# Two-layer transformer trunk with memory, band and stick-breaking attention

A Trainium2 kernel in Tile, and a series of changes to it. Each change is traced through the code, then its result is given.

Weight pieces of 128 x 1024 are streamed in a fixed list: `prepare()` loads `raw` on the SP queue, rounds it to `hi` on ScalarE and forms `lo` on VectorE, and `weights()` hands the pieces out in that order. `tokens_major` and `features_major` run the split products on TensorE into `acc` banks of `ps_mm`, and a callback evacuates the banks. Attention heads, norms and statistics are Python generators that `slot()` advances one step after each weight piece, so their instructions are interleaved with the projections in program order. They use `ps_s`, `ps_t` and `ps_y`, and the SBUF pools `wide`, `nar`, `tiny` and `grp`. All semaphores come from the recorded reads and writes of tiles, and a tile waits for its slot at its first write.

## The inputs

The reference program's inputs, by name, type and shape:

~~~text
x: float32 [1, 256, 2048]
mem: float32 [1, 256, 2048]
norm_attn: float32 [2, 2048]
norm_mem: float32 [2, 2048]
norm_mlp: float32 [2, 2048]
w_in_a: float32 [1, 2048, 5120]
qk_gain_a: float32 [1, 2, 128]
rel_bias: float32 [1, 513, 12]
norm_kv: float32 [2048]
w_kv_shared: float32 [2048, 3072]
w_q_b: float32 [1, 2048, 2048]
w_mem_kv: float32 [2, 2048, 1024]
qk_gain_mem: float32 [2, 2, 128]
w_o: float32 [2, 2048, 2048]
w_mlp_in: float32 [2, 2048, 8192]
w_mlp_out: float32 [2, 8192, 2048]
~~~

## The kernel

This version passes the check below.

~~~python
from collections import deque
from contextlib import ExitStack
import concourse.bass as bass
import concourse.tile as tile
from concourse import mybir
from concourse.masks import make_identity
from concourse._compat import with_exitstack
F32 = mybir.dt.float32
F32R = mybir.dt.float32r
AF = mybir.ActivationFunctionType
ALU = mybir.AluOpType
AX = mybir.AxisListType
PSUM = bass.MemoryType.PSUM
P = 128
D = 2048
T = 256
KT = D // P
NH = 12
NM = 4
HD = 128
FF = 8192
NCH = FF // D
EPS = 1e-6
QSCALE = HD ** -0.5
MASKED = -3.0e38
REL = 513
G_ATTN0, G_ATTN1, G_MEM0, G_MEM1, G_MLP0, G_MLP1, G_KV = (16 * i for i in range(7))
G_QK = 7 * 16
N_SMALL = G_QK + 6
WO_ORDER = [12, 13, 14, 15] + list(range(12))
AHEAD = 3
@with_exitstack
def trunk(
    ctx: ExitStack,
    tc: tile.TileContext,
    x_t: bass.AP,
    mem_t: bass.AP,
    small: bass.AP,
    rel: bass.AP,
    w_in: bass.AP,
    w_mem: bass.AP,
    w_kv_v: bass.AP,
    w_kv_k: bass.AP,
    w_q: bass.AP,
    w_qm: bass.AP,
    w_o: bass.AP,
    w_up: bass.AP,
    w_down: bass.AP,
    out: bass.AP,
):
    nc = tc.nc
    const = ctx.enter_context(tc.tile_pool(name="const", bufs=1))
    raws = ctx.enter_context(tc.tile_pool(name="raws", bufs=5))
    his = ctx.enter_context(tc.tile_pool(name="his", bufs=4))
    los = ctx.enter_context(tc.tile_pool(name="los", bufs=4))
    acts = ctx.enter_context(tc.tile_pool(name="acts", bufs=2))
    grp = ctx.enter_context(tc.tile_pool(name="grp", bufs=13))
    wide = ctx.enter_context(tc.tile_pool(name="wide", bufs=8))
    nar = ctx.enter_context(tc.tile_pool(name="nar", bufs=6))
    tiny = ctx.enter_context(tc.tile_pool(name="tiny", bufs=4))
    ps_mm = ctx.enter_context(tc.tile_pool(name="ps_mm", bufs=4, space=PSUM))
    ps_s = ctx.enter_context(tc.tile_pool(name="ps_s", bufs=2, space=PSUM))
    ps_t = ctx.enter_context(tc.tile_pool(name="ps_t", bufs=1, space=PSUM))
    ps_y = ctx.enter_context(tc.tile_pool(name="ps_y", bufs=1, space=PSUM))
    sm = const.tile([P, N_SMALL], F32, name="sm")
    nc.scalar.dma_start(sm[:], small)
    ident = const.tile([P, P], F32, name="ident")
    make_identity(nc, ident[:])
    ones = const.tile([P, P], F32, name="ones")
    nc.gpsimd.memset(ones[:], 1.0)
    neg_ones = const.tile([P, P], F32, name="neg_ones")
    nc.gpsimd.memset(neg_ones[:], -1.0)
    neg_tri = const.tile([P, P], F32, name="neg_tri")
    nc.gpsimd.affine_select(
        out=neg_tri[:], in_=neg_ones[:], pattern=[[-1, P]], compare_op=ALU.is_ge,
        fill=0.0, base=0, channel_multiplier=1,
    )
    neg_half = const.tile([P, 4], F32, name="neg_half")
    nc.gpsimd.memset(neg_half[:], -0.5)
    stream = []
    prepared = deque()
    state = {"next": 0}
    def prepare():
        i = state["next"]
        if i >= len(stream):
            return
        state["next"] = i + 1
        raw = raws.tile([P, 1024], F32, name=f"raw{i}", tag="raw")
        nc.sync.dma_start(raw[:], stream[i])
        hi = his.tile([P, 1024], F32R, name=f"hi{i}", tag="hi")
        nc.scalar.copy(hi[:], raw[:])
        lo = los.tile([P, 1024], F32R, name=f"lo{i}", tag="lo")
        nc.vector.tensor_tensor(lo[:], raw[:], hi[:].bitcast(F32), op=ALU.subtract)
        prepared.append((hi, lo))
    def weights():
        while len(prepared) < AHEAD + 1 and state["next"] < len(stream):
            prepare()
        return prepared.popleft()
    waiting = deque()
    active = []
    clock = {"slot": 0, "last": -99}
    def start_side(g):
        active.append(g)
    def queue_side(g, gap):
        waiting.append((g, gap, clock["slot"] + 5))
    def slot():
        clock["slot"] += 1
        if waiting and clock["slot"] >= max(clock["last"] + waiting[0][1], waiting[0][2]):
            active.append(waiting.popleft()[0])
            clock["last"] = clock["slot"]
        for g in list(active):
            try:
                next(g)
            except StopIteration:
                active.remove(g)
    def finish_side():
        while waiting or active:
            slot()
    def mm(o, lhs, rhs, start, stop):
        nc.tensor.matmul(o, lhs, rhs, start=start, stop=stop)
    def tokens_major(act, evacuate):
        banks = [ps_mm.tile([P, 512], F32, name="acc", tag="acc") for _ in range(2)]
        for half in range(8):
            hi, lo = weights()
            for k2 in range(2):
                kt = 2 * half + k2
                h512 = hi[:, k2 * 512 : (k2 + 1) * 512]
                l512 = lo[:, k2 * 512 : (k2 + 1) * 512]
                for m in range(2):
                    a_hi = act[:, kt, m * P : (m + 1) * P]
                    a_lo = act[:, kt, T + m * P : T + (m + 1) * P]
                    mm(banks[m][:], a_hi, h512, kt == 0, False)
                    mm(banks[m][:], a_hi, l512, False, False)
                    mm(banks[m][:], a_lo, h512, False, kt == KT - 1)
            if half == 7:
                evacuate(banks)
            slot()
    def half_unit(bank, act, order, first, last):
        hi, lo = weights()
        for k8 in range(8):
            kt = order[k8]
            w = slice(k8 * P, (k8 + 1) * P)
            mm(bank[:], hi[:, w], act[:, kt, :], first and k8 == 0, False)
            mm(bank[:, T:], lo[:, w], act[:, kt, :T], False, last and k8 == 7)
    def features_major(act, evacuate, order=tuple(range(KT))):
        bank = ps_mm.tile([P, 512], F32, name="acc", tag="acc")
        half_unit(bank, act, order[:8], True, False)
        slot()
        half_unit(bank, act, order[8:], False, True)
        evacuate(bank)
        slot()
    def low_part(bank):
        low = nar.tile([P, T], F32, name="low", tag="nar")
        nc.scalar.copy(low[:], bank[:, T:])
        return low
    def split_scaled(dst, kt, src, gain):
        nc.scalar.activation(dst[:, kt, :T], src, AF.Copy, scale=sm[:, gain + kt : gain + kt + 1])
        nc.vector.scalar_tensor_tensor(
            out=dst[:, kt, T:], in0=src, scalar=sm[:, gain + kt : gain + kt + 1],
            in1=dst[:, kt, :T].bitcast(F32), op0=ALU.mult, op1=ALU.subtract,
        )
    def split_psum(dst, kt, src):
        nc.scalar.copy(dst[:, kt, :T], src)
        nc.vector.tensor_tensor(
            dst[:, kt, T:], src, dst[:, kt, :T].bitcast(F32), op=ALU.subtract
        )
    def add_square(acc, src, first):
        if first:
            nc.gpsimd.tensor_tensor(acc[:], src, src, op=ALU.mult)
        else:
            sq = nar.tile([P, T], F32, name="sq", tag="nar")
            nc.gpsimd.tensor_tensor(sq[:], src, src, op=ALU.mult)
            nc.gpsimd.tensor_tensor(acc[:], acc[:], sq[:], op=ALU.add)
    def square_sum(name):
        return const.tile([P, T], F32, name=name, tag="sqsum", bufs=2)
    def token_stats(acc, name):
        ps = ps_y.tile([P, 512], F32, name="stat", tag="y")
        for m in range(2):
            mm(ps[:, 2 * m : 2 * m + 2], acc[:, m * P : (m + 1) * P], ones[:, 0:2], True, True)
        ms = const.tile([P, 4], F32, name=f"ms_{name}")
        nc.vector.tensor_scalar(
            ms[:], ps[:, 0:4], 1.0 / D, EPS, op0=ALU.mult, op1=ALU.add
        )
        r = const.tile([P, 4], F32, name=f"r_{name}")
        nc.gpsimd.tensor_tensor(r[:], ms[:], neg_half[:], op=ALU.pow)
        eps_ms = const.tile([P, 4], F32, name=f"em_{name}")
        nc.vector.tensor_scalar_mul(eps_ms[:], ms[:], EPS)
        return r, eps_ms
    def spread(r, scale, name):
        ps = ps_y.tile([P, 512], F32, name="spread", tag="y")
        for m in range(2):
            dg = nar.tile([P, P], F32, name="dg", tag="nar")
            nc.vector.tensor_scalar_mul(dg[:], ident[:], r[:, 2 * m : 2 * m + 1])
            mm(ps[:, m * P : (m + 1) * P], ones[:], dg[:], True, True)
        rb = const.tile([P, T], F32, name=f"rb_{name}")
        nc.vector.tensor_copy(rb[:], ps[:, :T])
        rbs = const.tile([P, T], F32, name=f"rbs_{name}")
        nc.vector.tensor_scalar_mul(rbs[:], rb[:], scale)
        return rb, rbs
    def inverse_square(acc, name):
        ps = ps_y.tile([P, 512], F32, name="inv", tag="y")
        mm(ps[:, :T], ones[:], acc[:], True, True)
        r2 = const.tile([P, T], F32, name=f"r2_{name}", tag="r2")
        nc.vector.tensor_scalar(r2[:], ps[:, :T], 1.0 / D, EPS, op0=ALU.mult, op1=ALU.add)
        nc.vector.reciprocal(r2[:], r2[:])
        return r2
    def normed_heads(banks, eps_ms, gain, dst):
        def half(m):
            sq = wide.tile([P, 512], F32, name="sqw", tag="wide")
            nc.scalar.activation(sq[:], banks[m][:], AF.Square)
            ss = tiny.tile([P, 4], F32, name="ss", tag="ss")
            nc.vector.tensor_reduce(
                ss[:], sq[:].rearrange("p (h d) -> p h d", d=HD), AX.X, ALU.add
            )
            ms = tiny.tile([P, 4], F32, name="msq", tag="msq")
            nc.vector.tensor_scalar(
                ms[:], ss[:], 1.0 / HD, eps_ms[:, 2 * m : 2 * m + 1], op0=ALU.mult, op1=ALU.add
            )
            s = tiny.tile([P, 4], F32, name="sroot", tag="sroot")
            nc.gpsimd.tensor_tensor(s[:], ms[:], neg_half[:], op=ALU.pow)
            qn = wide.tile([P, 512], F32, name="qn", tag="wide")
            nc.vector.tensor_tensor(
                qn[:].rearrange("p (h d) -> p h d", d=HD),
                banks[m][:].rearrange("p (h d) -> p h d", d=HD),
                s[:].unsqueeze(2).to_broadcast([P, 4, HD]),
                op=ALU.mult,
            )
            return qn
        def side():
            qns = [half(0), half(1)]
            yield
            yield
            for m in range(2):
                yield
                tp = ps_t.tile([P, 512], F32, name="tp", tag="t")
                for j in range(4):
                    nc.tensor.transpose(
                        tp[:, j * P : (j + 1) * P], qns[m][:, j * P : (j + 1) * P], ident[:]
                    )
                nc.scalar.activation(
                    dst.rearrange("p (h t) -> p h t", t=T)[:, :, m * P : (m + 1) * P],
                    tp[:].rearrange("p (h t) -> p h t", t=P),
                    AF.Copy,
                    scale=gain,
                )
        g = side()
        next(g)
        start_side(g)
    def value_heads(banks, r, dst):
        for m in range(2):
            nc.scalar.activation(
                dst[:, m * 512 : (m + 1) * 512], banks[m][:], AF.Copy,
                scale=r[:, 2 * m : 2 * m + 1],
            )
    def heads4(name):
        return grp.tile([P, 1024], F32, name=name, tag="g4")
    def soft_tail(p, spans, rs, vt, j, y, head):
        for m, (lo, hi) in enumerate(spans):
            nc.vector.tensor_scalar_mul(p[:, lo:hi], p[:, lo:hi], rs[:, m : m + 1])
        n = spans[-1][1]
        tp = None
        blocks = []
        for m, (lo, hi) in enumerate(spans):
            for k in range((hi - lo) // P):
                blocks.append((k, m, lo + k * P))
        blocks.sort()
        yield
        tp = ps_t.tile([P, 512], F32, name="tp", tag="t")
        for i, (k, m, c) in enumerate(blocks):
            nc.tensor.transpose(tp[:, i * P : (i + 1) * P], p[:, c : c + P], ident[:])
        pt = wide.tile([P, 512], F32, name="pt", tag="wide")
        nc.scalar.copy(pt[:, :n], tp[:, :n])
        yield
        yp = ps_y.tile([P, 512], F32, name="yp", tag="y")
        n0 = sum(1 for b in blocks if b[0] == 0) * P
        v0 = vt[:, j * HD : (j + 1) * HD]
        v1 = vt[:, 512 + j * HD : 512 + (j + 1) * HD]
        mm(yp[:, :T], v0, pt[:, :n0], True, False)
        mm(yp[:, T - (n - n0) : T], v1, pt[:, n0:n], False, True)
        split_psum(y, head, yp[:, :T])
    def mem_head(qm, km, vm, j, y):
        s = ps_s.tile([P, 512], F32, name="s", tag="s")
        k = km[:, j * T : (j + 1) * T]
        for m in range(2):
            q = qm[:, j * T + m * P : j * T + (m + 1) * P]
            mm(s[:, m * T : (m + 1) * T], q, k, True, True)
        nmax = tiny.tile([P, 2], F32, name="nmax", tag="nmax")
        nc.vector.tensor_reduce(
            nmax[:], s[:].rearrange("p (m k) -> p m k", k=T), AX.X, ALU.max, negate=True
        )
        p = wide.tile([P, 512], F32, name="p", tag="wide")
        sums = tiny.tile([P, 2], F32, name="sums", tag="sums")
        for m in range(2):
            nc.scalar.activation(
                p[:, m * T : (m + 1) * T], s[:, m * T : (m + 1) * T], AF.Exp,
                bias=nmax[:, m : m + 1], accum_out=sums[:, m : m + 1],
            )
        rs = tiny.tile([P, 2], F32, name="rs", tag="rs")
        nc.vector.reciprocal(rs[:], sums[:])
        yield
        yield from soft_tail(p, [(0, T), (T, 2 * T)], rs, vm, j, y, NH + j)
    def band_head(qt, kt_, vt, j, head, y):
        bias = nar.tile([P, T], F32, name="bias", tag="bias", bufs=2)
        nc.sync.dma_start(
            bias[:],
            bass.AP(tensor=rel.tensor, offset=rel.offset + head * REL + 129, ap=[[1, P], [1, T]]),
        )
        nc.gpsimd.memset(bias[0:64, 0:64], MASKED)
        yield
        yield
        s = ps_s.tile([P, 512], F32, name="s", tag="s")
        q0 = qt[:, j * T : j * T + P]
        q1 = qt[:, j * T + P : (j + 1) * T]
        mm(s[:, 0:P], q0, kt_[:, j * T : j * T + P], True, True)
        mm(s[:, P : P + T], q1, kt_[:, j * T : (j + 1) * T], True, True)
        ns = wide.tile([P, 512], F32, name="ns", tag="wide")
        nmax = tiny.tile([P, 2], F32, name="nmax", tag="nmax")
        for m, (lo, hi) in enumerate([(0, P), (P, P + T)]):
            n = hi - lo
            nc.vector.tensor_tensor_reduce(
                out=ns[:, lo:hi], in0=s[:, lo:hi], in1=bias[:, n - 1 :: -1] if n < T else bias[:, ::-1],
                scale=-1.0, scalar=-MASKED, op0=ALU.add, op1=ALU.min,
                accum_out=nmax[:, m : m + 1],
            )
        p = ns
        sums = tiny.tile([P, 2], F32, name="sums", tag="sums")
        for m, (lo, hi) in enumerate([(0, P), (P, P + T)]):
            nc.scalar.activation(
                p[:, lo:hi], ns[:, lo:hi], AF.Exp, bias=nmax[:, m : m + 1], scale=-1.0,
                accum_out=sums[:, m : m + 1],
            )
        rs = tiny.tile([P, 2], F32, name="rs", tag="rs")
        nc.vector.reciprocal(rs[:], sums[:])
        yield
        yield from soft_tail(p, [(0, P), (P, P + T)], rs, vt, j, y, head)
    def strict(t):
        v = t.rearrange("p (b t) -> p b t", t=P)[:, 0:3:2, :]
        nc.gpsimd.affine_select(
            out=v, in_=v, pattern=[[0, 2], [1, P]], compare_op=ALU.is_gt, fill=0.0, base=0,
            channel_multiplier=-1,
        )
    def stick_head(q, kt_, vt, j, head, y):
        N = T + P
        z = ps_s.tile([P, 512], F32, name="z", tag="s")
        def zmm(o, lhs, rhs, start, stop):
            nc.tensor.matmul(o, lhs, rhs, start=start, stop=stop, skip_group_check=True)
        k0 = kt_[:, j * T : j * T + P]
        k1 = kt_[:, j * T + P : (j + 1) * T]
        zmm(z[:, :T], k0, q[:], True, False)
        zmm(z[:, T:N], k1, q[:, P:], False, True)
        e = wide.tile([P, 512], F32, name="e", tag="wide")
        nc.scalar.activation(e[:, :N], z[:, :N], AF.Abs)
        nc.scalar.activation(e[:, :N], e[:, :N], AF.Exp, scale=-1.0)
        nc.scalar.activation(e[:, :N], e[:, :N], AF.Ln, bias=1.0)
        sp = wide.tile([P, 512], F32, name="sp", tag="wide")
        nc.vector.scalar_tensor_tensor(
            out=sp[:, :N], in0=z[:, :N], scalar=0.0, in1=e[:, :N], op0=ALU.max, op1=ALU.add
        )
        strict(sp[:, :N])
        yield
        yield
        zmm(z[:, :T], neg_tri[:], sp[:, :T], False, False)
        zmm(z[:, P:T], neg_ones[:], sp[:, T:N], False, False)
        zmm(z[:, T:N], neg_tri[:], sp[:, T:N], False, True)
        a = wide.tile([P, 512], F32, name="a", tag="wide")
        nc.scalar.activation(a[:, :N], z[:, :N], AF.Exp)
        strict(a[:, :N])
        yield
        yield
        yp = ps_y.tile([P, 512], F32, name="yp", tag="y")
        mm(yp[:, :T], vt[:, j * HD : (j + 1) * HD], a[:, :T], True, False)
        mm(yp[:, P:T], vt[:, 512 + j * HD : 512 + (j + 1) * HD], a[:, T:N], False, True)
        split_psum(y, head, yp[:, :T])
    def new_act(name):
        return acts.tile([P, KT, 2 * T], F32R, name=name, tag="act")
    def load_tokens(src, name):
        chunks = []
        for c in range(4):
            t = heads4(f"{name}{c}")
            nc.scalar.dma_start(t[:], src[c])
            chunks.append(t)
        return lambda kt: chunks[kt // 4][:, (kt % 4) * T : (kt % 4 + 1) * T]
    def wide_group(w):
        stream.extend(w[h] for h in range(8))
    for l in range(2):
        for g in range(2):
            wide_group(w_mem[l, g])
    wide_group(w_in[9])
    for i in range(3):
        for part in (2, 0, 1):
            wide_group(w_in[3 * part + i])
    def wo_stream(l):
        first = [0, 1, 2]
        for h in range(2):
            for o in first:
                stream.append(w_o[l, o, h])
        for o in range(3, KT):
            for h in range(2):
                stream.append(w_o[l, o, h])
    def mlp_stream(l):
        for c in range(NCH):
            for f in range(KT):
                for h in range(2):
                    stream.append(w_up[l, c * KT + f, h])
            for o in range(KT):
                for h in range(2):
                    stream.append(w_down[l, o, 2 * c + h])
    wo_stream(0)
    mlp_stream(0)
    for g in range(3):
        wide_group(w_kv_v[g])
    for h in range(NH):
        for u in range(2):
            stream.append(w_kv_k[h, u])
    wide_group(w_qm[0])
    for h in range(NH):
        for u in range(2):
            stream.append(w_q[h, u])
    wo_stream(1)
    mlp_stream(1)
    mem = load_tokens(mem_t, "memc")
    for _ in range(2):
        prepare()
    mg0 = new_act("mg0")
    mem_sq = square_sum("mem_sq")
    for kt in range(KT):
        split_scaled(mg0, kt, mem(kt), G_MEM0)
        if kt == 3:
            prepare()
            prepare()
        add_square(mem_sq, mem(kt), kt == 0)
    xs = load_tokens(x_t, "xc")
    mg1 = new_act("mg1")
    x_sq = square_sum("x_sq")
    def spaced(fn, n, per):
        for i in range(0, n, per):
            for k in range(i, min(i + per, n)):
                fn(k)
            yield
    start_side(spaced(lambda kt: split_scaled(mg1, kt, mem(kt), G_MEM1), KT, 1))
    start_side(spaced(lambda kt: add_square(x_sq, xs(kt), kt == 0), KT, 1))
    mstat = {}
    def mem_stat_side():
        for _ in range(5):
            yield
        mstat["r"], mstat["em"] = token_stats(mem_sq, "mem")
    start_side(mem_stat_side())
    km, vm = [], []
    xg = None
    for l, mg in enumerate((mg0, mg1)):
        if l == 1:
            xg = new_act("xg")
            start_side(spaced(lambda kt: split_scaled(xg, kt, xs(kt), G_ATTN0), KT, 2))
        k_, v_ = heads4(f"km{l}"), heads4(f"vm{l}")
        g = G_QK + 2 * (1 + l) + 1
        tokens_major(
            mg, lambda b, k_=k_, g=g: normed_heads(b, mstat["em"], sm[:, g : g + 1], k_[:])
        )
        tokens_major(mg, lambda b, v_=v_: value_heads(b, mstat["r"], v_))
        km.append(k_)
        vm.append(v_)
    gq = const.tile([P, 3], F32, name="gq")
    for i in range(3):
        nc.vector.tensor_scalar_mul(
            gq[:, i : i + 1], sm[:, G_QK + 2 * i : G_QK + 2 * i + 1], QSCALE
        )
    def out_proj(l, y, resid, done):
        def evac(o, bank):
            low = low_part(bank)
            r = resid(o)
            low2 = nar.tile([P, T], F32, name="low2", tag="nar")
            nc.gpsimd.tensor_tensor(low2[:], low[:], r, op=ALU.add)
            nc.vector.tensor_tensor(r, bank[:, :T], low2[:], op=ALU.add)
            done(o)
        banks = []
        for o in range(3):
            bank = ps_mm.tile([P, 512], F32, name="acc", tag="acc")
            half_unit(bank, y, WO_ORDER[:8], True, False)
            banks.append(bank)
            slot()
        finish_side()
        for o in range(3):
            half_unit(banks[o], y, WO_ORDER[8:], False, True)
            evac(o, banks[o])
            slot()
        for o in range(3, KT):
            features_major(y, lambda b, o=o: evac(o, b), WO_ORDER)
    def mlp(l, xg_, sq, h, done):
        r2 = inverse_square(sq, f"mlp{l}")
        for c in range(NCH):
            hid = new_act(f"hid{l}_{c}")
            def up(f, bank):
                low = low_part(bank)
                t = nar.tile([P, T], F32, name="up", tag="nar")
                nc.vector.tensor_tensor(t[:], bank[:, :T], low[:], op=ALU.add)
                a = nar.tile([P, T], F32, name="upsq", tag="nar")
                nc.vector.scalar_tensor_tensor(
                    out=a[:], in0=t[:], scalar=0.0, in1=t[:], op0=ALU.max, op1=ALU.mult
                )
                nc.scalar.copy(hid[:, f, :T], a[:])
                nc.gpsimd.tensor_tensor(
                    hid[:, f, T:], a[:], hid[:, f, :T].bitcast(F32), op=ALU.subtract
                )
            for f in range(KT):
                features_major(xg_, lambda b, f=f: up(f, b))
            def down(o, bank):
                low = low_part(bank)
                t = nar.tile([P, T], F32, name="dn", tag="nar")
                nc.vector.tensor_tensor(t[:], bank[:, :T], low[:], op=ALU.add)
                nc.gpsimd.tensor_tensor(t[:], t[:], r2[:], op=ALU.mult)
                nc.gpsimd.tensor_tensor(h(o), h(o), t[:], op=ALU.add)
                if c == NCH - 1:
                    done(o)
            for o in range(KT):
                features_major(hid, lambda b, o=o: down(o, b))
    def x_stat_side():
        yield
        mstat["xr"], mstat["xem"] = token_stats(x_sq, "x")
    start_side(x_stat_side())
    qm = heads4("qm0")
    tokens_major(xg, lambda b: normed_heads(b, mstat["xem"], gq[:, 1:2], qm[:]))
    y = new_act("y0")
    for j in range(NM):
        queue_side(mem_head(qm, km[0], vm[0], j, y), 4)
    for i in range(3):
        v_, q_, k_ = heads4(f"v{i}"), heads4(f"q{i}"), heads4(f"k{i}")
        tokens_major(xg, lambda b: value_heads(b, mstat["xr"], v_))
        tokens_major(xg, lambda b: normed_heads(b, mstat["xem"], gq[:, 0:1], q_[:]))
        tokens_major(
            xg, lambda b: normed_heads(b, mstat["xem"], sm[:, G_QK + 1 : G_QK + 2], k_[:])
        )
        for j in range(4):
            queue_side(band_head(q_, k_, v_, j, 4 * i + j, y), 4 if i < 2 else 1)
    def stored(src, name):
        return load_tokens(src, name)
    h = stored(x_t, "h")
    mg = {}
    def after_attn(l, gain):
        mg["xg"] = new_act(f"mlpx{l}")
        mg["sq"] = square_sum(f"mlpsq{l}")
        def done(o):
            split_scaled(mg["xg"], o, h(o), gain)
            add_square(mg["sq"], h(o), o == 0)
        return done
    out_proj(0, y, h, after_attn(0, G_MLP0))
    kvx = {}
    def to_b(o):
        if o == 0:
            kvx["xg"] = new_act("kvx")
            kvx["sq"] = square_sum("kvsq")
        split_scaled(kvx["xg"], o, h(o), G_KV)
        add_square(kvx["sq"], h(o), o == 0)
    mlp(0, mg["xg"], mg["sq"], h, to_b)
    qx = new_act("qx")
    start_side(spaced(lambda kt: split_scaled(qx, kt, h(kt), G_ATTN1), KT, 1))
    bst = {}
    def b_stat_side():
        yield
        yield
        yield
        bst["r"], bst["em"] = token_stats(kvx["sq"], "b")
        yield
        yield
        bst["rb"], bst["rbs"] = spread(bst["r"], QSCALE, "b")
    start_side(b_stat_side())
    vb, kb = [], []
    for g in range(3):
        v_ = heads4(f"vb{g}")
        tokens_major(kvx["xg"], lambda b: value_heads(b, bst["r"], v_))
        vb.append(v_)
    def scaled(bank, dst, rb):
        low = low_part(bank)
        t = nar.tile([P, T], F32, name="sc", tag="nar")
        nc.vector.tensor_tensor(t[:], bank[:, :T], low[:], op=ALU.add)
        nc.gpsimd.tensor_tensor(dst, t[:], rb[:], op=ALU.mult)
    for g in range(3):
        kb.append(heads4(f"kb{g}"))
    for hd in range(NH):
        dst = kb[hd // 4][:, (hd % 4) * T : (hd % 4 + 1) * T]
        features_major(kvx["xg"], lambda b: scaled(b, dst, bst["rb"]))
    qm = heads4("qm1")
    tokens_major(qx, lambda b: normed_heads(b, bst["em"], gq[:, 2:3], qm[:]))
    y = new_act("y1")
    def delayed(g, n):
        for _ in range(n):
            yield
        yield from g
    for hd in range(NH):
        q = nar.tile([P, T], F32, name=f"qb{hd}", tag="qb", bufs=3)
        features_major(qx, lambda b: scaled(b, q[:], bst["rbs"]))
        start_side(delayed(stick_head(q, kb[hd // 4], vb[hd // 4], hd % 4, hd, y), 1))
        if hd in (2, 4, 6, 8):
            j = hd // 2 - 1
            start_side(mem_head(qm, km[1], vm[1], j, y))
    out_proj(1, y, h, after_attn(1, G_MLP1))
    def store(o):
        nc.sync.dma_start(out[o], h(o))
    mlp(1, mg["xg"], mg["sq"], h, store)
def _columns(v):
    return v.reshape(KT, P).T
def _wide(w):
    k, n = w.shape
    return w.reshape(8, 2, P, n // 512, 512).transpose(3, 0, 2, 1, 4).reshape(n // 512, 8, P, 1024)
def _narrow(w, order=None):
    k, n = w.shape
    t = w.reshape(k // P, P, n // P, P)
    if order is not None:
        t = t[order]
    return t.reshape(k // 1024, 8, P, n // P, P).transpose(3, 0, 2, 1, 4).reshape(n // P, k // 1024, P, 1024)
def _tokens(x):
    return x.T.reshape(4, 4, P, T).transpose(0, 2, 1, 3).reshape(4, P, 1024)
def kernel(**inputs):
    import numpy as np
    import concourse.bacc as bacc
    from concourse.bass_utils import run_bass_kernel_spmd
    a = {k: np.asarray(v) for k, v in inputs.items()}
    W = NH * HD
    small = np.concatenate(
        [_columns(a["norm_attn"][0]), _columns(a["norm_attn"][1])]
        + [_columns(a["norm_mem"][0]), _columns(a["norm_mem"][1])]
        + [_columns(a["norm_mlp"][0]), _columns(a["norm_mlp"][1]), _columns(a["norm_kv"])]
        + [a["qk_gain_a"][0].T, a["qk_gain_mem"][0].T, a["qk_gain_mem"][1].T],
        axis=1,
    )
    kv = a["w_kv_shared"]
    given = {
        "x_t": _tokens(a["x"][0]),
        "mem_t": _tokens(a["mem"][0]),
        "small": small,
        "rel": a["rel_bias"][0].T,
        "w_in": _wide(a["w_in_a"][0]),
        "w_mem": np.stack([_wide(w) for w in a["w_mem_kv"]]),
        "w_kv_v": _wide(kv[:, W:]),
        "w_kv_k": _narrow(kv[:, :W]),
        "w_q": _narrow(a["w_q_b"][0][:, :W]),
        "w_qm": _wide(a["w_q_b"][0][:, W:]),
        "w_o": np.stack([_narrow(w, WO_ORDER) for w in a["w_o"]]),
        "w_up": np.stack([_narrow(w) for w in a["w_mlp_in"]]),
        "w_down": np.stack([_narrow(w) for w in a["w_mlp_out"]]),
    }
    given = {f"in_{k}": np.ascontiguousarray(v) for k, v in given.items()}
    nc = bacc.Bacc("TRN2", target_bir_lowering=False, num_devices=1)
    args = [
        nc.dram_tensor(k, v.shape, mybir.dt.from_np(v.dtype), kind="ExternalInput").ap()
        for k, v in given.items()
    ]
    out = nc.dram_tensor("out_t", (KT, P, T), F32, kind="ExternalOutput").ap()
    with tile.TileContext(nc) as tc:
        trunk(tc, *args, out)
    r = run_bass_kernel_spmd(nc, [given], core_ids=[0])
    got = np.asarray(r.results[0]["out_t"])
    return np.ascontiguousarray(got.reshape(D, T).T)[None]
~~~

## The check

Each version is built for the chip and then run in the instruction-level simulator with its race detector on. The run must end, and the outputs must be finite and agree with the reference within bounds. A version can fail by a data race (a PSUM bank conflict among them), a semaphore race, a deadlock, NaN or inf, wrong values, a read of memory that it has not written, or a refusal by the build. The simulator fills memory that was never written with NaN and refuses most reads of bytes that still belong to an earlier tile. Tile gives a tile its slot at its first write; tiles of one tag take their slots in the order in which the code first writes them, while other ready work may be reordered; a deadlock over slots is found when the kernel is built.

## Change 1, to the kernel above

~~~diff
--- before.py
+++ after.py
@@ -268,7 +268,7 @@
         tp = ps_t.tile([P, 512], F32, name="tp", tag="t")
         for i, (k, m, c) in enumerate(blocks):
             nc.tensor.transpose(tp[:, i * P : (i + 1) * P], p[:, c : c + P], ident[:])
-        pt = wide.tile([P, 512], F32, name="pt", tag="wide")
+        pt = wide.tile([P, 512], F32, name="pt", tag="pt")
         nc.scalar.copy(pt[:, :n], tp[:, :n])
         yield
         yp = ps_y.tile([P, 512], F32, name="yp", tag="y")
~~~

The change gives the `pt` tile in `soft_tail` its own tag, `pt`, in the `wide` pool, where it had shared the tag `wide` with the other score tiles. Two things are to be checked: whether the eight slots that tag `pt` adds fit in SBUF beside all other pools, and whether the tiles left on tag `wide` still get slots in first-write order without a deadlock.

`wide` is opened with `bufs=8`, and each tag owns that many slots. Tag `pt` therefore adds eight slots of [P, 512] F32 at 2 KiB, 16 KiB per partition beside the 16 KiB of tag `wide`. Apart from `const`, the other pools opened before `nar` are `raws` 20 KiB, `his` 16, `los` 16, `acts` 64 and `grp` 52, which makes 200 KiB with `wide` at 32. In `const`, `sm` takes 472 bytes, four [P, P] tiles 2 KiB, two `sqsum` slots 2 KiB, and `rb`, `rbs` and `r2` 3 KiB: more than 7.4 KiB.

The Trainium skill's page "SBUF — State Buffer" gives about 208 KiB usable per partition. Under 0.6 KiB remains when `nar` is placed. That pool needs six `nar`, two `bias` and three `qb` slots of 1 KiB, 11 KiB in all.

The tiles left on tag `wide` are `sqw`, `qn`, `p`, `ns`, `e`, `sp` and `a`. With `pt` out of the order, each waits for the same tile or an earlier one, so no circle forms there. The build stops at placing `nar`.

Verdict: the build refuses it.

Result: the version was refused by the build.

~~~text
ValueError: Not enough space for pool "nar" with 11 kb per partition, max_allocated=0 in MemoryType.SB. There was 0.03125 kb per partition left
  Pool allocated at kernel.py:59
  line 649, in kernel: trunk(tc, *args, out)
~~~

## Change 2, to the kernel above

~~~diff
--- before.py
+++ after.py
@@ -62,6 +62,9 @@
     ps_s = ctx.enter_context(tc.tile_pool(name="ps_s", bufs=2, space=PSUM))
     ps_t = ctx.enter_context(tc.tile_pool(name="ps_t", bufs=1, space=PSUM))
     ps_y = ctx.enter_context(tc.tile_pool(name="ps_y", bufs=1, space=PSUM))
+    warm = const.tile([P, 4], F32, name="warm")
+    nc.vector.memset(warm[:], 0.0)
+    nc.scalar.copy(warm[:], warm[:])
     sm = const.tile([P, N_SMALL], F32, name="sm")
     nc.scalar.dma_start(sm[:], small)
     ident = const.tile([P, P], F32, name="ident")
@@ -86,11 +89,17 @@
             return
         state["next"] = i + 1
         raw = raws.tile([P, 1024], F32, name=f"raw{i}", tag="raw")
-        nc.sync.dma_start(raw[:], stream[i])
         hi = his.tile([P, 1024], F32R, name=f"hi{i}", tag="hi")
-        nc.scalar.copy(hi[:], raw[:])
         lo = los.tile([P, 1024], F32R, name=f"lo{i}", tag="lo")
-        nc.vector.tensor_tensor(lo[:], raw[:], hi[:].bitcast(F32), op=ALU.subtract)
+        step = 512 if i == 0 else 1024
+        for c in range(0, 1024, step):
+            nc.sync.dma_start(raw[:, c : c + step], stream[i][:, c : c + step])
+        for c in range(0, 1024, step):
+            part = slice(c, c + step)
+            nc.scalar.copy(hi[:, part], raw[:, part])
+            nc.vector.tensor_tensor(
+                lo[:, part], raw[:, part], hi[:, part].bitcast(F32), op=ALU.subtract
+            )
         prepared.append((hi, lo))
     def weights():
         while len(prepared) < AHEAD + 1 and state["next"] < len(stream):
~~~

The change adds a small `warm` tile that is zeroed and copied onto itself, and makes `prepare()` load and split the first weight piece in two column halves. Two things are to be checked: whether the two halves write every column of `raw`, `hi` and `lo` before any reader, and whether the in-place copy of `warm` reads only bytes that the memset has written.

For `i == 0` the `step` is 512 and `c` takes 0 and 512, so two DMAs write columns 0–511 and 512–1023 of `raw` from the same columns of `stream[0]`. For each `part`, the copy reads that half of `raw` and fills that half of `hi`; the subtract reads both and fills that half of `lo`. Every other piece makes one trip of 1024. `prepared.append((hi, lo))` follows both trips, so each matmul is traced after all its columns are written and carries the recorded dependency. First writes remain `raw`, `hi`, `lo`, in three separate pools, so moving the `tile()` calls changes no slot order.

`nc.vector.memset(warm[:], 0.0)` writes all four columns on 128 partitions, and `nc.scalar.copy(warm[:], warm[:])` reads exactly those. The read-after-write between VectorE and ScalarE gets a semaphore. Each element goes back to its own address, so no unread element is overwritten. The tile adds 16 bytes before padding to pools that total about 204 KiB, within the roughly 208 usable.

Verdict: it passes the check.

Result: the version passed the check.

## Change 3, on top of change 2

~~~diff
--- before.py
+++ after.py
@@ -29,6 +29,7 @@
 N_SMALL = G_QK + 6
 WO_ORDER = [12, 13, 14, 15] + list(range(12))
 AHEAD = 3
+FIRST = 4
 @with_exitstack
 def trunk(
     ctx: ExitStack,
@@ -382,11 +383,13 @@
         split_psum(y, head, yp[:, :T])
     def new_act(name):
         return acts.tile([P, KT, 2 * T], F32R, name=name, tag="act")
-    def load_tokens(src, name):
+    def load_tokens(src, name, first=1024):
         chunks = []
         for c in range(4):
             t = heads4(f"{name}{c}")
-            nc.scalar.dma_start(t[:], src[c])
+            step = first if c == 0 else 1024
+            for i in range(0, 1024, step):
+                nc.scalar.dma_start(t[:, i : i + step], src[c, :, i : i + step])
             chunks.append(t)
         return lambda kt: chunks[kt // 4][:, (kt % 4) * T : (kt % 4 + 1) * T]
     def wide_group(w):
@@ -399,11 +402,11 @@
         for part in (2, 0, 1):
             wide_group(w_in[3 * part + i])
     def wo_stream(l):
-        first = [0, 1, 2]
+        first = range(FIRST)
         for h in range(2):
             for o in first:
                 stream.append(w_o[l, o, h])
-        for o in range(3, KT):
+        for o in range(FIRST, KT):
             for h in range(2):
                 stream.append(w_o[l, o, h])
     def mlp_stream(l):
@@ -427,35 +430,43 @@
             stream.append(w_q[h, u])
     wo_stream(1)
     mlp_stream(1)
-    mem = load_tokens(mem_t, "memc")
-    for _ in range(2):
-        prepare()
-    mg0 = new_act("mg0")
-    mem_sq = square_sum("mem_sq")
-    for kt in range(KT):
-        split_scaled(mg0, kt, mem(kt), G_MEM0)
-        if kt == 3:
-            prepare()
-            prepare()
-        add_square(mem_sq, mem(kt), kt == 0)
-    xs = load_tokens(x_t, "xc")
-    mg1 = new_act("mg1")
-    x_sq = square_sum("x_sq")
-    def spaced(fn, n, per):
-        for i in range(0, n, per):
+    def spaced(fn, n, per, start=0):
+        for i in range(start, n, per):
             for k in range(i, min(i + per, n)):
                 fn(k)
             yield
-    start_side(spaced(lambda kt: split_scaled(mg1, kt, mem(kt), G_MEM1), KT, 1))
-    start_side(spaced(lambda kt: add_square(x_sq, xs(kt), kt == 0), KT, 1))
+    def delayed(g, n):
+        for _ in range(n):
+            yield
+        yield from g
+    mem = load_tokens(mem_t, "memc", 512)
+    mg0 = new_act("mg0")
+    mem_sq = square_sum("mem_sq")
+    def mem_split(kt):
+        split_scaled(mg0, kt, mem(kt), G_MEM0)
+    for i in range(3):
+        prepare()
+        mem_split(2 * i)
+        mem_split(2 * i + 1)
+    start_side(spaced(mem_split, KT, 2, start=6))
+    start_side(spaced(lambda kt: add_square(mem_sq, mem(kt), kt == 0), KT, 2))
+    mg1 = new_act("mg1")
+    start_side(delayed(spaced(lambda kt: split_scaled(mg1, kt, mem(kt), G_MEM1), KT, 2), 6))
     mstat = {}
+    xg = None
+    xs = None
     def mem_stat_side():
-        for _ in range(5):
+        mstat["r"], mstat["em"] = token_stats(mem_sq, "mem")
+        yield
+    start_side(delayed(mem_stat_side(), 9))
+    km, vm = [], []
+    def later(fn, n):
+        def side():
+            for _ in range(n):
+                yield
+            fn()
             yield
-        mstat["r"], mstat["em"] = token_stats(mem_sq, "mem")
-    start_side(mem_stat_side())
-    km, vm = [], []
-    xg = None
+        start_side(side())
     for l, mg in enumerate((mg0, mg1)):
         if l == 1:
             xg = new_act("xg")
@@ -463,8 +474,15 @@
         k_, v_ = heads4(f"km{l}"), heads4(f"vm{l}")
         g = G_QK + 2 * (1 + l) + 1
         tokens_major(
-            mg, lambda b, k_=k_, g=g: normed_heads(b, mstat["em"], sm[:, g : g + 1], k_[:])
-        )
+            mg,
+            lambda b, k_=k_, g=g: later(
+                lambda: normed_heads(b, mstat["em"], sm[:, g : g + 1], k_[:]), 3 if l == 0 else 0
+            ),
+        )
+        if l == 0:
+            xs = load_tokens(x_t, "xc")
+            x_sq = square_sum("x_sq")
+            start_side(delayed(spaced(lambda kt: add_square(x_sq, xs(kt), kt == 0), KT, 1), 4))
         tokens_major(mg, lambda b, v_=v_: value_heads(b, mstat["r"], v_))
         km.append(k_)
         vm.append(v_)
@@ -482,20 +500,23 @@
             nc.vector.tensor_tensor(r, bank[:, :T], low2[:], op=ALU.add)
             done(o)
         banks = []
-        for o in range(3):
+        for o in range(FIRST):
             bank = ps_mm.tile([P, 512], F32, name="acc", tag="acc")
             half_unit(bank, y, WO_ORDER[:8], True, False)
             banks.append(bank)
             slot()
         finish_side()
-        for o in range(3):
+        for o in range(FIRST):
             half_unit(banks[o], y, WO_ORDER[8:], False, True)
             evac(o, banks[o])
             slot()
-        for o in range(3, KT):
+        for o in range(FIRST, KT):
             features_major(y, lambda b, o=o: evac(o, b), WO_ORDER)
     def mlp(l, xg_, sq, h, done):
-        r2 = inverse_square(sq, f"mlp{l}")
+        inv = {}
+        def inverse():
+            inv["r2"] = inverse_square(sq, f"mlp{l}")
+        later(inverse, 4)
         for c in range(NCH):
             hid = new_act(f"hid{l}_{c}")
             def up(f, bank):
@@ -516,7 +537,7 @@
                 low = low_part(bank)
                 t = nar.tile([P, T], F32, name="dn", tag="nar")
                 nc.vector.tensor_tensor(t[:], bank[:, :T], low[:], op=ALU.add)
-                nc.gpsimd.tensor_tensor(t[:], t[:], r2[:], op=ALU.mult)
+                nc.gpsimd.tensor_tensor(t[:], t[:], inv["r2"][:], op=ALU.mult)
                 nc.gpsimd.tensor_tensor(h(o), h(o), t[:], op=ALU.add)
                 if c == NCH - 1:
                     done(o)
@@ -590,10 +611,6 @@
     qm = heads4("qm1")
     tokens_major(qx, lambda b: normed_heads(b, bst["em"], gq[:, 2:3], qm[:]))
     y = new_act("y1")
-    def delayed(g, n):
-        for _ in range(n):
-            yield
-        yield from g
     for hd in range(NH):
         q = nar.tile([P, T], F32, name=f"qb{hd}", tag="qb", bufs=3)
         features_major(qx, lambda b: scaled(b, q[:], bst["rbs"]))
~~~

The change spreads the opening `mem` and `x` work over side generators, delays `normed_heads` and `inverse_square` by slots, and raises the opening `out_proj` group to four banks. Two things are to be checked: whether `mg0`, `mstat` and `inv["r2"]` are written before each use in program order, and whether four held `acc` banks leave nothing up to their evacuation needing another `ps_mm` slot.

`mem_split` writes `kt` 0 to 5 of `mg0` before the first matmul. The side with `start=6` adds a pair per slot, 6 and 7 in slot 1 through 14 and 15 in slot 5. Half 3 of `tokens_major` is the first to read pair 6, 7, and it follows slot 3; each later half keeps that lead. `mem_sq` fills in slots 1 to 8, `mem_stat_side` sets `mstat` in slot 10, and the `later` side, started just before slot 8, calls `normed_heads` in slot 11. `value_heads` follows slot 15. `mg1` fills in slots 7 to 14, before its first group begins after slot 16, and `x_sq` in slots 13 to 28, before `x_stat_side` reads it in slot 34. `inverse` runs in the fifth slot of `mlp`; `down` comes after 32.

`ps_mm` has four slots. The delayed `normed_heads` holds two and the value group takes two; the next `acc` is written after slot 16, past both evacuations. In `out_proj` four `acc` tiles fill the pool. The heads run by `slot()` and `finish_side()` use `ps_s`, `ps_t` and `ps_y`. The second loop writes and evacuates held banks only, before `features_major` takes a fifth tile. `wo_stream` orders its pieces by the same `FIRST`.

Verdict: it passes the check.

Result: the version passed the check.

## Change 4, on top of change 3

~~~diff
--- before.py
+++ after.py
@@ -63,9 +63,6 @@
     ps_s = ctx.enter_context(tc.tile_pool(name="ps_s", bufs=2, space=PSUM))
     ps_t = ctx.enter_context(tc.tile_pool(name="ps_t", bufs=1, space=PSUM))
     ps_y = ctx.enter_context(tc.tile_pool(name="ps_y", bufs=1, space=PSUM))
-    warm = const.tile([P, 4], F32, name="warm")
-    nc.vector.memset(warm[:], 0.0)
-    nc.scalar.copy(warm[:], warm[:])
     sm = const.tile([P, N_SMALL], F32, name="sm")
     nc.scalar.dma_start(sm[:], small)
     ident = const.tile([P, P], F32, name="ident")
@@ -90,17 +87,11 @@
             return
         state["next"] = i + 1
         raw = raws.tile([P, 1024], F32, name=f"raw{i}", tag="raw")
+        nc.sync.dma_start(raw[:], stream[i])
         hi = his.tile([P, 1024], F32R, name=f"hi{i}", tag="hi")
+        nc.scalar.copy(hi[:], raw[:])
         lo = los.tile([P, 1024], F32R, name=f"lo{i}", tag="lo")
-        step = 512 if i == 0 else 1024
-        for c in range(0, 1024, step):
-            nc.sync.dma_start(raw[:, c : c + step], stream[i][:, c : c + step])
-        for c in range(0, 1024, step):
-            part = slice(c, c + step)
-            nc.scalar.copy(hi[:, part], raw[:, part])
-            nc.vector.tensor_tensor(
-                lo[:, part], raw[:, part], hi[:, part].bitcast(F32), op=ALU.subtract
-            )
+        nc.vector.tensor_tensor(lo[:], raw[:], hi[:].bitcast(F32), op=ALU.subtract)
         prepared.append((hi, lo))
     def weights():
         while len(prepared) < AHEAD + 1 and state["next"] < len(stream):
~~~

The change removes the `warm` tile and its two instructions, and returns `prepare()` to one whole-tile load, copy and subtract for every weight piece. Two things are to be checked: whether `raw`, `hi` and `lo` are each fully written before their readers for every piece, the first included, and whether the startup order of `prepare()` and `mem_split` holds without `warm` and the halved first piece.

For every `i`, `nc.sync.dma_start(raw[:], stream[i])` writes all 1024 columns, `nc.scalar.copy(hi[:], raw[:])` reads them and fills `hi`, and the subtract reads both and fills `lo`. `prepared.append((hi, lo))` stands last, and `weights()` returns only entries of `prepared`, so each matmul on a piece is traced after that piece's three whole-tile writes, piece 0 included. `weights()` tops `prepared` up to `AHEAD + 1`, four pieces, which fills the four slots of `his` and of `los`. Piece 4 is first written in the second `weights()` call, after the 12 matmuls that read piece 0 have been traced, so its slot can be released.

At startup three passes each run `prepare()` and two `mem_split` calls, so `kt` 0 to 5 precede half 0, and the first `weights()` call prepares the fourth piece. Pair 6, 7 is written in slot 1, ahead of half 3. `mem_split` reads `sm` and the `memc` chunks, loaded on the scalar queue, and the first copy into `hi` depends on its own load. `warm` was named only in its three removed lines, so nothing in this order rested on it.

Verdict: it passes the check.

Result: the version passed the check.
